# A change to a kernel

A Trainium2 kernel in raw Bass. Each change is traced through the code before it is run; then its result is given, and at the end why.

## The inputs

From the reference program:

~~~python
D_MODEL = 1024
BATCH = 1
SEQ = 512
DEPTH = 2
CHUNK = 64
N_A = max(1, DEPTH // 2)
N_B = DEPTH - N_A
GDN_HEADS = 8
GDN_HEAD_DIM = 128
GDN_WIDTH = GDN_HEADS * GDN_HEAD_DIM
CONV_WIDTH = 4
SB_HEADS = 16
SB_HEAD_DIM = 64
SB_WIDTH = SB_HEADS * SB_HEAD_DIM
Q_BLOCK = 128
EPS = 1e-6
DEPTH_2 = 1
HEAD_DIM = 64
MIX_WIDTH = D_MODEL
FOURIER_WIDTH = MIX_WIDTH // 2
ATTN_WIDTH = MIX_WIDTH - FOURIER_WIDTH
N_FOURIER_GROUPS = FOURIER_WIDTH // HEAD_DIM
N_SLOTS = ATTN_WIDTH // HEAD_DIM
DILATED_CONFIGS = ((128, 1), (512, 4), (2048, 16))
N_CFG = len(DILATED_CONFIGS)
N_ATTN_HEADS = N_SLOTS * N_CFG
QKV_WIDTH = N_ATTN_HEADS * HEAD_DIM
IN_WIDTH = 2 * FOURIER_WIDTH + 3 * QKV_WIDTH + ATTN_WIDTH
SPLIT_POINTS = tuple(int(p) for p in np.cumsum([FOURIER_WIDTH, FOURIER_WIDTH, QKV_WIDTH, QKV_WIDTH, QKV_WIDTH]))
NORM_EPS = 1e-6
MASK_VALUE = -1e30
_drawn_inputs = setup_inputs
def setup_inputs(seed=0):
    out = dict(first_inputs(seed))
    for name, value in second_inputs(seed + 1).items():
        if name != "x":
            out[name + "_2"] = value
    return out
def setup_inputs(seed=0):
    import zlib
    import numpy as np
    out = dict(_drawn_inputs(seed))
    spreads = {}
    factors = {'norm_g': 7.386,
     'b_ada': 2.792,
     'o_gain_a': 8.0,
     'kv_norm_g': 8.0,
     'b_ada_kv': 8.0,
     'k_gain': 8.0,
     'q_gain_b': 8.0,
     'norm_w_2': 6.51,
     'q_norm_w_2': 8.0,
     'k_norm_w_2': 8.0}
    for name, (base, spread) in spreads.items():
        noise = np.random.default_rng([zlib.crc32(name.encode()), seed]).standard_normal(out[name].shape)
        drawn = base * np.exp(spread * noise) if base else spread * noise
        out[name] = __import__('jax').numpy.asarray(drawn.astype(out[name].dtype))
    for name, factor in factors.items():
        out[name] = (out[name] * factor).astype(out[name].dtype)
    return out
~~~

## The kernel

This version passes the check below. Parts that the changes do not touch are left out, as marked.

~~~python
from contextlib import ExitStack
import numpy as np
import concourse.bass as bass
from concourse import mybir
F32 = mybir.dt.float32
F32R = mybir.dt.float32r
BF16 = mybir.dt.bfloat16
I32 = mybir.dt.int32
ALU = mybir.AluOpType
ACT = mybir.ActivationFunctionType
LN_EXP = "natural_log_exp_and_others"
T, D = 512, 1024
KD = D // 128
NT = T // 128
HG, CH = 8, 64
HB = 16
HS, NCLS = 8, 4
EPS = 1e-6
BIG = 1e30
LEVELS = [2, 4, 8, 16, 32]
_C = {}
_at = 0
for _name, _n in (("ident", 128), ("ones", 128), ("onesbd", 128), ("tri", 128), ("half0", 128), ("half1", 128),
                  ("decmask", 128), ("m1t", 128), ("lev", 64 * len(LEVELS)), ("negtri", 128), ("negones", 128), ("strict", 128),
                  ("band", 128), ("eps", 1), ("first32", 1)):
    _C[_name] = (_at, _at + _n)
    _at += _n
N_CST = _at
def constants():
# ... lines 30 to 33 left out
    def put(name, v):
        cst[:, _C[name][0]:_C[name][1]] = v
# ... lines 36 to 38 left out
    put("tri", same & (p <= c))
    put("half0", np.broadcast_to(p < CH, (128, 128)))
    put("half1", np.broadcast_to(p >= CH, (128, 128)))
    put("decmask", np.where(same & (p <= c), 0.0, -BIG))
    put("m1t", (p // 2 == c // 2) & (p < c))
# ... lines 44 to 51 left out
    put("eps", EPS)
    put("first32", p % 32 == 0)
    def dft(n):
        angle = 2 * np.pi * (np.outer(np.arange(n), np.arange(n)) % n) / n
        return np.cos(angle) / np.sqrt(n), np.sin(angle) / np.sqrt(n)
    cs, ss = dft(T)
    dft_t = np.stack([cs, ss], 1).astype(np.float32)
# ... lines 59 to 70 left out
    bias = np.stack([np.where(d[:, None, :] >= 0, -slopes[None, :, None] * d[:, None, :], -BIG)
                     for d in (dist_a, dist_b)])
    return {"cst": cst, "dft_t": dft_t, "dft_d": dft_d, "pick": pick.reshape(8, 512),
            "bias": bias.astype(np.float32)}
def mixer_stack(nc, x, c, norm_g, w_ada, b_ada, w_in_a, conv_w_a, a_log_a, dt_bias_a, o_gain_a, w_out_a,
                kv_norm_g, w_ada_kv, b_ada_kv, w_kv, k_gain, w_in_b, q_gain_b, w_out_b, norm_w_2, w_in_2,
                q_norm_w_2, k_norm_w_2, w_fourier_2, w_out_2, cst, dft_t, dft_d, pick, bias, out):
    ctx = ExitStack()
    with ctx:
        def sb(name, shape, dt=F32, scope=None):
            return (scope or ctx).enter_context(nc.sbuf_tensor(name, shape, dt))
        def sem(name):
            return ctx.enter_context(nc.semaphore(name))
        xT = sb("xT", [128, KD, T])
        raw = sb("raw", [128, 2, 2048])
        cs = sb("cs", [128, N_CST])
        cols1 = sb("cols1", [128, 104])
        cols2 = sb("cols2", [128, 122])
        mods = sb("mods", [128, 64])
        amul = sb("amul", [128, 3, KD])
        cact = sb("cact", [128, KD])
        arow = sb("arow", [128, 256])
        qcol = sb("qcol", [128, 16])
        gt = sb("gt", [128, 16, 32])
        bandbf = sb("bandbf", [128, 2, 128], BF16)
        nmx = sb("nmx", [128, 2, 4, HS])
        sme = sb("sme", [128, 2, 4, HS])
        def C(name):
            return cs[:, _C[name][0]:_C[name][1]]
        ident, ones, onesbd, tri = C("ident"), C("ones"), C("onesbd"), C("tri")
        epsc = C("eps")
        with ExitStack() as scope:
            whi = sb("whi", [128, 2, 2048], F32R, scope)
            wlo = sb("wlo", [128, 2, 2048], F32R, scope)
            with ExitStack() as s2:
                work4 = sb("work4", [128, 4, 512], F32, s2)
                tmpu = sb("tmpu", [128, 2, 512], F32, s2)
                rbuf = sb("rbuf", [128, 2, 512], F32, s2)
            with ExitStack() as s2:
                att = sb("att", [128, 3, 1280], F32, s2)
            with ExitStack() as s2:
                sc2 = sb("sc2", [128, 2, 512], F32, s2)
                p2 = sb("p2", [128, 2, 512], F32, s2)
# ... lines 114 to 128 left out
        hold = sb("hold", [128, 12288])
        assert hold is not None
        with ExitStack() as A:
            with ExitStack() as s2:
# ... lines 133 to 136 left out
            with ExitStack() as s2:
                XT = sb("XT", [128, HG, NT, 128], F32, s2)
# ... lines 139 to 155 left out
            V = sb("V", [128, NT, HG, 128], F32, A)
# ... lines 157 to 184 left out
                gf = sb("gf", [128, 4, T], F32, s2)
                pf = sb("pf", [128, NT, 2, 512], F32, s2)
                dfts = sb("dfts", [128, NT, 2, 512], F32, s2)
                wfs = sb("wfs", [64, 8, 64], F32, s2)
                dds = sb("dds", [64, 2, 128], F32, s2)
                wbd = sb("wbd", [128, 4, 2, 128], F32, s2)
            qB = sb("qB", [128, 8, T], F32, Cc)
            with ExitStack() as s2:
                st8 = sb("st8", [8, 8, T], F32, s2)
            kB = sb("kB", [128, 8, T], F32, Cc)
            with ExitStack() as s2:
                kA = sb("kA", [128, 4, T], F32, s2)
                vA = sb("vA", [128, 5, 512], F32, s2)
            with ExitStack() as s2:
                vB = sb("vB", [128, NCLS, 2, 512], F32, s2)
                picks = sb("picks", [8, 4, 128], F32, s2)
            pad_c = sb("pad_c", [128, 18 * 256], F32, Cc)
            biast = sb("biast", [128, 2, 2, 256], F32, Cc)
            vst = sb("vst", [128, 2, 512], F32, Cc)
        ps = ctx.enter_context(nc.psum_tensor("ps", [128, 8, 512], F32))
        dense = [ps[:, b, :] for b in range(4)]
        modps, modrow = ps[:, 7, 0:64], ps[:, 7, 128:384]
        baps = ps[:, 6, :]
        w2q, w2k, w2v = 1024, 2560, 4096
        blocks = ([(w_in_a[0], 512 * i, "ch") for i in range(6)] + [(w_in_a[0], 3072 + 512 * i, "t") for i in range(2)]
                  + [(w_out_a[0], 512 * i, "ch") for i in range(2)]
                  + [(w_kv, 512 * i, "ch") for i in range(2)] + [(w_kv, 1024 + 512 * i, "t") for i in range(2)]
                  + [(w_in_b[0], 512 * i, "ch") for i in range(4)] + [(w_out_b[0], 512 * i, "ch") for i in range(2)]
                  + [(w_in_2, 0, "ch"), (w_in_2, 512, "ch"), (w_in_2, 5632, "ch"),
                     (w_in_2, w2q, "ch"), (w_in_2, w2k, "ch"), (w_in_2, w2v, "t"),
                     (w_in_2, w2q + 512, "ch"), (w_in_2, w2q + 1024, "ch"),
                     (w_in_2, w2k + 512, "ch"), (w_in_2, w2k + 1024, "ch"),
                     (w_in_2, w2v + 512, "t"), (w_in_2, w2v + 1024, "t")]
                  + [(w_out_2, 512 * i, "t") for i in range(2)])
        (D_QKV, D_Z, D_OUTA, D_KB, D_VB, D_QB, D_ZB, D_OUTB, D_U, D_GF, D_GA, D_QA2, D_KA2, D_VA2, D_QB2, D_KB2, D_VB2,
         D_OUT2) = (0, 6, 8, 10, 12, 14, 16, 18, 20, 21, 22, 23, 24, 25, 26, 28, 30, 32)
        ada = ([(w_ada[0], 512 * i) for i in range(6)] + [(w_ada[1], 512 * i) for i in range(6)]
               + [(w_ada_kv, 512 * i) for i in range(4)])
        EARLY = 4
        order = ([("dense", d) for d in range(D_OUTA)]
                 + [("ada", a) for a in range(EARLY, 16)] + [("dense", d) for d in range(D_OUTA, len(blocks))])
        load_of = {what: r for r, what in enumerate(order)}
        def raw_ch(s):
            return raw[:, s, :].rearrange("p (k n) -> p k n", k=KD)
        def early(u):
            return (ada_a if u < 4 else ada_b)[:, u % 4, :].rearrange("p (k n) -> p k n", k=KD)
        halves = [sum(kind == "t" for _, _, kind in blocks[:d]) for d in range(len(blocks))]
        def unit_used(eng, d, s):
            if blocks[d][2] == "ch":
                eng.wait_ge(dense_full, 4 * d + 2 * s + 2)
            elif s == 0:
                eng.wait_ge(half_done, halves[d] + 1)
            else:
                eng.wait_ge(dense_full, 4 * d + 4)
        def unit(buf, s, kind):
            return buf[:, s, :].rearrange("p (k n) -> p k n", k=KD if kind == "ch" else KD // 2)
        SQ_A, SQ_GDN, SQ_B, SQ_KB, SQ_QB, SQ_C, SQ_QA2, SQ_KA2, SQ_QB2, SQ_KB2 = 0, 8, 24, 32, 40, 48, 56, 60, 64, 72
        G_A, G_GDN, G_B, G_KB, G_QB, G_C, G_QA2, G_KA2, G_QB2, G_KB2 = 0, 1, 17, 18, 26, 34, 35, 39, 43, 51
        def ssbank(g):
            return ps[:, 4 + g % 2, :]
        (cst_loaded, rows_loaded, x_loaded, small_loaded, cols_full, cols_ready, cact_ready, xt_full, xt_ready,
         ada_done, mods_ready, sq_ready, sq_used, ss_read, r_ready, u_ready, hhi_ready, hlo_ready, wba_split,
         ba_full) = (sem(n) for n in (
             "cst_loaded", "rows_loaded", "x_loaded", "small_loaded", "cols_full", "cols_ready", "cact_ready",
             "xt_full", "xt_ready", "ada_done", "mods_ready", "sq_ready", "sq_used", "ss_read", "r_ready", "u_ready",
             "hhi_ready", "hlo_ready", "wba_split", "ba_full"))
        ada_loaded = [sem(f"ada_loaded{u}") for u in range(2 * EARLY)]
        raw_loaded = [sem(f"raw_loaded{s}") for s in range(2)]
        hi_ready, lo_ready, half_done, dense_full = (sem(n) for n in ("hi_ready", "lo_ready", "half_done", "dense_full"))
# ... lines 254 to 271 left out
        (fc_loaded, wf_full, wbd_done, pf_full, pf_done, f_full, yf_done, va_zero, sco_full,
         sco_done, exp_done, pt_full, pt_done, wv_full, n_done, st_full, st_done, mixw_act, mixw_dve, pk_full, mixp_done,
         mixhi_done, mixlo_done, out2_done, stored) = (sem(n) for n in (
             "fc_loaded", "wf_full", "wbd_done", "pf_full", "pf_done", "f_full", "yf_done", "va_zero", "sco_full", "sco_done", "exp_done", "pt_full", "pt_done", "wv_full", "n_done", "st_full",
             "st_done", "mixw_act", "mixw_dve", "pk_full", "mixp_done", "mixhi_done", "mixlo_done", "out2_done", "stored"))
        bf_ready, mixt_done, row_done, mod_full = (sem(n) for n in ("bf_ready", "mixt_done", "row_done", "mod_full"))
        bat_done = sem("bat_done")
        v_moved = [sem(f"v_moved{s}") for s in range(2)]
# ... lines 280 to 283 left out
        def even(ap, b):
            return ap.rearrange("p i (n two b) -> p i n two b", two=2, b=b)[:, :, :, 0, :]
        def odd(ap, b):
            return ap.rearrange("p i (n two b) -> p i n two b", two=2, b=b)[:, :, :, 1, :]
        @block.sync
        def _(sp):
            def raw_free(r, s):
                what, n = order[r - 1]
                sp.wait_ge(ada_done if what == "ada" else lo_ready, 2 * n + s + 1)
            def load(r):
                what, n = order[r]
                for s in range(2):
                    if r:
                        raw_free(r, s)
                    if what == "dense" and blocks[n][2] == "t":
                        w, col, _ = blocks[n]
                        src = w[512 * s:512 * s + 512, col:col + 512].rearrange("(k p) n -> p k n", p=128)
                        dst = unit(raw, s, "t")
                    else:
                        w, col = ada[n] if what == "ada" else blocks[n][:2]
                        src = w[:, col + 256 * s:col + 256 * s + 256].rearrange("(k p) n -> p k n", p=128)
                        dst = raw_ch(s)
                    sp.dma_start(dst, src).then_inc(raw_loaded[s], 16)
            sp.dma_start(xnat[:, :, :], x[0].rearrange("(i p) n -> p i n", p=128)).then_inc(x_loaded, 16)
            for u in range(2 * EARLY):
                sp.dma_start(early(u), w_ada[0][:, 256 * u:256 * u + 256].rearrange("(k p) n -> p k n", p=128)
                             ).then_inc(ada_loaded[u], 16)
            load(0)
            with sp.Fori(1, 6) as i:
                for s in range(2):
                    sp.wait_ge(lo_ready, i * 2 + (s - 1))
                    src = w_in_a[0][:, bass.ds(i * 512 + 256 * s, 256)].rearrange("(k p) n -> p k n", p=128)
                    sp.dma_start(raw_ch(s), src).then_inc(raw_loaded[s], 16)
            for r in range(load_of["dense", 6], len(order)):
                load(r)
            for b in range(2):
                for t in range(NT):
                    sp.wait_ge(out2_done, 4 * b + t + 1)
                    sp.dma_start(out[0, 128 * t:128 * t + 128, 512 * b:512 * b + 512],
                                 qB[:, 4 * b + t, :]).then_inc(stored, 16)
            sp.wait_ge(stored, 16 * 2 * NT)
        @block.gpsimd
        def _(pool):
            def split_lo(d, s):
                pool.wait_ge(hi_ready, 2 * d + s + 1)
                pool.tensor_tensor(wlo[:, s, :], raw[:, s, :], whi[:, s, :].bitcast(F32),
                                   ALU.subtract).then_inc(lo_ready, 1)
# ... lines 331 to 337 left out
            for d in (D_Z, D_Z + 1):
                for s in range(2):
                    split_lo(d, s)
            identb = ident.unsqueeze(1).broadcast_to([128, 4, 128])
            def restore(p, lv, s):
                pool.tensor_copy(yib[:, s, lv % 2, :, :], identb).then_inc(yi_init, 1)
# ... lines 344 to 362 left out
            for t in range(NT):
                z = zs[:, t, :].rearrange("p (h n) -> p h n", h=HG)
                pool.tensor_tensor(z, z, ogain[:, :].unsqueeze(1).broadcast_to([128, HG, 128]),
                                   ALU.mult).then_inc(gz_done, 1)
            pool.wait_ge(gate_act, 9)
            for j in range(1, 2 * NT - 1):
                for g in range(2):
                    hs = slice(4 * g, 4 * g + 4)
                    pool.wait_ge(s_done, 2 * (j - 1) + g + 1)
                    decay = gt[:, 12 + j % 2, 8 * (j // 2) + 4 * g:8 * (j // 2) + 4 * g + 4]
                    pool.tensor_tensor(Sgl[:, hs, :], Sst[:, hs, :], decay.unsqueeze(2).broadcast_to([128, 4, 128]),
                                       ALU.mult).then_inc(sg_done, 1)
            for d in range(D_OUTA, D_OUTB):
# ... lines 376 to 387 left out
        def _(act):
            A = nc.scalar.activation
            def rowdma(dst, src):
                act.dma_start(dst, src).then_inc(rows_loaded, 16)
            def as_rows(v, k):
                return v.rearrange("(r p) -> r p", r=k)
            act.dma_start(cs[:, :], cst).then_inc(cst_loaded, 16)
            rowdma(rows[0:8, 0, :], as_rows(c[0], 8))
# ... lines 396 to 411 left out
            def split_hi(d, s):
                act.wait_ge(raw_loaded[s], 16 * (load_of["dense", d] + 1))
                if d:
                    unit_used(act, d - 1, s)
                A(whi[:, s, :], raw[:, s, :], ACT.Copy).then_inc(hi_ready, 1)
            def square(n, src):
                if n >= 4:
                    act.wait_ge(sq_used, n - 3)
                A(work4[:, n % 4, :], src, ACT.Square).then_inc(sq_ready, 1)
# ... lines 421 to 433 left out
            def root(g, summed, width):
                act.wait_ge(sq_used, summed)
                if g >= 2:
                    r_used(g - 2)
                A(rbuf[:, g % 2, :], ssbank(g), ACT.Ln, scale=1.0 / width, bias=epsc).then_inc(ss_read, 1)
                act.wait_ge(ss_read, g + 1)
                A(rbuf[:, g % 2, :], rbuf[:, g % 2, :], ACT.Exp, scale=-0.5).then_inc(r_ready, 1)
            def norm_hi(n, dst, shift):
                act.wait_ge(u_ready, n + 1)
                if shift is None:
                    A(dst, tmpu[:, n % 2, :], ACT.Copy).then_inc(hhi_ready, 1)
                else:
                    A(dst, tmpu[:, n % 2, :], ACT.Identity, bias=shift).then_inc(hhi_ready, 1)
            act.wait_ge(cols_ready, 1)
            A(cact[:, :], cols1[:, 0:8], ACT.Silu).then_inc(cact_ready, 1)
            nc.scalar.preload_act_table_set(LN_EXP)
            for k in range(KD):
# ... lines 451 to 462 left out
            def qkv_block(i):
                for s in range(2):
                    act.wait_ge(raw_loaded[s], (i + (load_of["dense", 0] + 2)) * 16)
                    act.wait_ge(dense_full, i * 4 + (2 * s + 2))
                    A(whi[:, s, :], raw[:, s, :], ACT.Copy).then_inc(hi_ready, 1)
                    for j in (2 * s, 2 * s + 1):
                        act.wait_ge(conv_done, i * 4 + (j + 1))
                        A(qkvT[:, bass.ds(i * 4 + j, 1), :].rearrange("p a n -> p (a n)"), work4[:, j, :],
                          ACT.Silu).then_inc(silu_done, 1)
# ... lines 472 to 475 left out
            def qk_norms(t0):
                for t in range(t0, t0 + 4):
                    square(SQ_GDN + t, qkvT[:, t, :])
                for t in range(t0, t0 + 4):
                    root(G_GDN + t, SQ_GDN + t + 1, 1)
            def z_silu(b):
                for t in range(NT):
                    act.wait_ge(dense_full, 4 * (D_Z + b) + t + 1)
                    A(zs[:, t, 512 * b:512 * b + 512], dense[t], ACT.Silu).then_inc(zs_done, 1)
# ... lines 485 to 556 left out
            def y_hi(i):
                for g in range(2):
                    n = 2 * i + g
                    act.wait_ge(y_tp, n + 1)
                    A(yA_hi[:, 4 * g:4 * g + 4, 128 * i:128 * i + 128],
                      ps[:, 6 + g, :].rearrange("p (h n) -> p h n", h=4), ACT.Copy).then_inc(yhi_done, 1)
# ... lines 563 to 571 left out
            def next_hi(d, s):
                if d + 1 < len(blocks):
                    split_hi(d + 1, s)
            def out_squares(d, base, n):
                for s in range(2):
                    next_hi(d, s)
                    for j in (2 * s, 2 * s + 1):
                        act.wait_ge(res_done, n + j + 1)
                        square(base + (n + j) % 8, xT[:, (n + j) % 8, :])
# ... lines 581 to 588 left out
            def row_squares(d, sq, src, n):
                for s in range(2):
                    next_hi(d, s)
                    for j in (2 * s, 2 * s + 1):
                        act.wait_ge(kq_done, n + j + 1)
                        square(sq + j, src(j))
            def roots(g, sq):
                for j in range(4):
                    root(g + j, sq + j + 1, 64)
            def copies(d, dst, done, func):
                for s in range(2):
                    next_hi(d, s)
                for j in range(4):
                    act.wait_ge(dense_full, 4 * d + j + 1)
                    A(dst(j), dense[j], func).then_inc(done, 1)
# ... lines 604 to 636 left out
            def head_logs(n):
                a = att[:, n % 3, :]
                act.wait_ge(qk_full, n + 1)
                if n >= 3:
                    act.wait_ge(pv_full, n - 2)
                A(a, logits(n % 2), ACT.Abs).then_inc(abs_done, 1)
                act.wait_ge(abs_done, n + 1)
                A(a, a, ACT.Exp, scale=-1.0).then_inc(e_done, 1)
                act.wait_ge(e_done, n + 1)
                A(a, a, ACT.Ln, bias=1.0).then_inc(l_done, 1)
            def head_weights(n):
                act.wait_ge(sfx_full, n + 1)
                A(att[:, n % 3, :], logits(n % 2), ACT.Exp).then_inc(wt_done, 1)
            def logits(s):
                return ps[:, 3 * s:3 * s + 3, :].rearrange("p b n -> p (b n)")[:, 0:1280]
            def yb_hi(kt):
                act.wait_ge(yb_done, kt + 1)
                A(yB_hi[:, kt, :], ybt[:, kt % 2, :], ACT.Copy).then_inc(ybhi_done, 1)
# ... lines 655 to 679 left out
            def v_tile(n, d, t, moves):
                act.wait_ge(dense_full, 4 * d + t + 1)
                if n >= 2:
                    act.wait_ge(v_moved[n % 2], v_count[n])
                A(vst[:, n % 2, :], dense[t], ACT.Copy).then_inc(v_done, 1)
                act.wait_ge(v_done, 8 + n + 1)
                for dst, src in moves(t, vst[:, n % 2, :]):
                    act.dma_start(dst, src).then_inc(v_moved[n % 2], 16)
            def moves_a(t, src):
                return [(vA[64:128, t, :], src[0:64, :]), (vA[0:64, t + 1, :], src[64:128, :])]
            def moves_b(cfg):
                return lambda t, src: [(vB[32 * t:32 * t + 32, r, cfg, :], src[r:128:4, :]) for r in range(NCLS)]
# ... lines 692 to 706 left out
            def bias_load(grp, hp):
                if hp >= 2:
                    act.wait_ge(sco_done, 32 * grp + 8 * (hp - 1))
                act.dma_start(biast[:, hp % 2, :, :], bias[grp, :, 2 * hp:2 * hp + 2, :]).then_inc(bias_loaded[hp % 2], 16)
# ... lines 711 to 728 left out
            def keep_sum(grp, hp, keep):
                act.wait_ge(wv_full, 16 * grp + 4 * hp + 4)
                A(keep[:, hp, :], ps[:, 6 + hp % 2, :], ACT.Copy).then_inc(n_done, 1)
# ... lines 732 to 777 left out
                act.wait_ge(mixp_done, hp + 1)
                A(mix_hi[:, 4 + hp, :], yst[:, hp % 2, :], ACT.Copy).then_inc(mixhi_done, 1)
            next_hi(D_OUT2, 0)
            next_hi(D_OUT2, 1)
        @block.vector
        def _(dve):
            STT, TT, copy = dve.scalar_tensor_tensor, dve.tensor_tensor, dve.tensor_copy
            dve.wait_ge(cst_loaded, 16)
            copy(bandbf[:, 0, :], ident)
            copy(bandbf[:, 1, :], C("band")).then_inc(bf_ready, 1)
            dve.wait_ge(cols_full, 1)
            copy(cols1[:, :], ps[:, 4, 0:104]).then_inc(cols_ready, 1)
            dve.wait_ge(cols_full, 2)
            copy(cols2[:, :], ps[:, 5, 0:122]).then_inc(cols_ready, 1)
            dve.wait_ge(cols_ready, 2)
            dve.tensor_scalar(qcol[:, 0:1], cols2[:, 121:122], 64.0 ** -0.5, None, ALU.mult).then_inc(bf_ready, 1)
            dve.tensor_scalar(qcol[:, 1:13], cols2[:, 96:108], 64.0 ** -0.5, None, ALU.mult).then_inc(bf_ready, 1)
            dve.wait_ge(wba_split, 1)
            TT(wba_lo[:, :, :], wba[:, :, :], wba_hi[:, :, :].bitcast(F32), ALU.subtract).then_inc(wba_split, 1)
            def ada_row(u):
                dve.wait_ge(ada_done, u + 1)
                copy(arow[:, :], modrow).then_inc(row_done, 1)
            for u in range(8):
                ada_row(u)
            dve.wait_ge(mod_full, 8)
            TT(mods[:, 0:16], modps[:, 0:16], cols1[:, 24:40], ALU.add).then_inc(mods_ready, 1)
            dve.wait_ge(mods_ready, 1)
            STT(amul[:, 0, :], mods[:, 8:16], 1.0, cols1[:, 8:16], ALU.add, ALU.mult).then_inc(mods_ready, 1)
            def norm(n0, g, mul, shift, hi, lo):
                dve.wait_ge(r_ready, g + 1)
                def low(k):
                    dve.wait_ge(hhi_ready, n0 + k + 1)
                    dve.wait_ge(u_ready, n0 + k + 1)
                    if shift is None:
                        TT(lo[:, k, :], tmpu[:, k % 2, :], hi[:, k, :].bitcast(F32), ALU.subtract).then_inc(hlo_ready, 1)
                    else:
                        STT(lo[:, k, :], tmpu[:, k % 2, :], mods[:, shift + k:shift + k + 1],
                            hi[:, k, :].bitcast(F32), ALU.add, ALU.subtract).then_inc(hlo_ready, 1)
                for k in range(KD):
                    if n0 + k >= 2:
                        dve.wait_ge(hlo_ready, n0 + k - 1)
                    STT(tmpu[:, k % 2, :], xT[:, k, :], mul[:, k:k + 1], rbuf[:, g % 2, :],
                        ALU.mult, ALU.mult).then_inc(u_ready, 1)
# ... lines 821 to 825 left out
            def conv_tile(i, j):
                y, src = work4[:, j, :], dense[j]
                def tap(n):
                    return cols2[:, bass.ds(i * 4 + (24 * n + j), 1)]
                dve.wait_ge(dense_full, i * 4 + (j + 1))
                dve.tensor_scalar(y, src, tap(3), None, ALU.mult).then_inc(conv_step, 1)
                for n in (1, 2):
                    dve.wait_ge(conv_step, i * 12 + (3 * j + n))
                    STT(y[:, n:], src[:, 0:T - n], tap(3 - n), y[:, n:], ALU.mult, ALU.add).then_inc(conv_step, 1)
                dve.wait_ge(conv_step, i * 12 + (3 * j + 3))
                STT(y[:, 3:], src[:, 0:T - 3], tap(0), y[:, 3:], ALU.mult, ALU.add).then_inc(conv_done, 1)
# ... lines 837 to 843 left out
            dve.wait_ge(ba_full, 1)
            copy(bat[:, :], ps[0:16, 6, :]).then_inc(bat_done, 1)
            def lengths(t0, t1):
                for t in range(t0, t1):
                    dve.wait_ge(r_ready, G_GDN + t + 1)
                    STT(qkvT[:, t, :], qkvT[:, t, :], 128.0 ** -0.5 if t < HG else 1.0, rbuf[:, (G_GDN + t) % 2, :],
                        ALU.mult, ALU.mult).then_inc(qkn_done, 1)
            dve.wait_ge(silu_done, 24)
            lengths(0, 4)
            def heads(ap):
                return ap.rearrange("p (i h) -> p i h", h=HG)
            ba = baps[:, 0:64].rearrange("p (i n) -> p i n", n=16)
            dve.wait_ge(ba_full, 2)
            dve.wait_ge(small_loaded, 64)
            TT(heads(gt[:, 0, :]), ba[:, :, 8:16], dtb[:, :].unsqueeze(1).broadcast_to([128, NT, HG]),
               ALU.add).then_inc(gate_dve, 1)
            copy(heads(gt[:, 1, :]), ba[:, :, 0:8]).then_inc(gate_dve, 1)
            dve.wait_ge(gate_act, 5)
            STT(gt[:, 15, :], gt[:, 0, :], 0.0, gt[:, 4, :], ALU.max, ALU.add).then_inc(gate_dve, 1)
            dve.wait_ge(gate_dve, 3)
            STT(heads(gt[:, 5, :]), heads(gt[:, 15, :]), -1.0, gt[:, 14, 0:8].unsqueeze(1).broadcast_to([128, NT, HG]),
                ALU.mult, ALU.mult).then_inc(gate_dve, 1)
            dve.tensor_scalar(gt[:, 3, :], gt[:, 3, :], 1.0, None, ALU.add).then_inc(gate_dve, 1)
# ... lines 867 to 871 left out
            dve.wait_ge(gate_pe, 4)
            copy(gt[:, 7, :], baps[:, 64:96]).then_inc(gate_dve, 1)
            dve.wait_ge(gate_dve, 8)
            TT(gt[:, 8, :], baps[:, 96:128], gt[:, 7, :], ALU.subtract).then_inc(gate_dve, 1)
            copy(gt[:, 12, :], baps[:, 128:160]).then_inc(gate_dve, 1)
            copy(gt[:, 13, :], baps[:, 160:192]).then_inc(gate_dve, 1)
            lengths(8, 16)
            rows_left = list(range(8, 32))
            def filler_row():
                if rows_left:
                    ada_row(rows_left.pop(0))
# ... lines 883 to 887 left out
                    def per_token(slot):
                        return heads(gt[:, slot, :])[:, :, h].unsqueeze(2).broadcast_to([128, NT, 128])
# ... lines 890 to 931 left out
            while rows_left:
                ada_row(rows_left.pop(0))
            dve.wait_ge(mod_full, 32)
            TT(mods[:, 16:64], modps[:, 16:64], cols1[:, 40:88], ALU.add).then_inc(mods_ready, 1)
            dve.wait_ge(mods_ready, 3)
            STT(amul[:, 1, :], mods[:, 56:64], 1.0, cols1[:, 88:96], ALU.add, ALU.mult).then_inc(mods_ready, 1)
            STT(amul[:, 2, :], mods[:, 32:40], 1.0, cols1[:, 16:24], ALU.add, ALU.mult).then_inc(mods_ready, 1)
            def gated(i):
                for g in range(2):
                    n = 2 * i + g
                    dve.wait_ge(or_done, 2 * n + 2)
                    dve.wait_ge(gz_done, i + 1)
                    for k in range(4):
                        h = 4 * g + k
                        m = STT(osb[:, h, :], osb[:, h, :], nmx[:, 0, g, k:k + 1], zs[:, i, 128 * h:128 * h + 128],
                                ALU.mult, ALU.mult)
                    m.then_inc(y_done, 1)
            def y_low(i):
                for g in range(2):
                    n = 2 * i + g
                    dve.wait_ge(yhi_done, n + 1)
                    ys = (slice(None), slice(4 * g, 4 * g + 4), slice(128 * i, 128 * i + 128))
                    TT(yA_lo[ys], ps[:, 6 + g, :].rearrange("p (h n) -> p h n", h=4), yA_hi[ys].bitcast(F32),
                       ALU.subtract).then_inc(ylo_done, 1)
            dve.wait_ge(w_evac, HG)
            for j in range(2 * NT):
# ... lines 958 to 965 left out
                if j < 2 * NT - 1:
                    for g in range(2):
# ... lines 968 to 970 left out
                        if j == 0:
                            copy(Sst[:, hs, :], su).then_inc(s_done, 1)
                        else:
                            dve.wait_ge(sg_done, 2 * (j - 1) + g + 1)
# ... lines 975 to 983 left out
            def residual(d, n, gate):
                for j in range(4):
                    m = (n + j) % 8
                    dve.wait_ge(dense_full, 4 * d + j + 1)
                    STT(xT[:, m, :], dense[j], mods[:, gate + m:gate + m + 1], xT[:, m, :],
                        ALU.mult, ALU.add).then_inc(res_done, 1)
# ... lines 990 to 994 left out
            def raw_rows(d, n, dst, classes=False):
                for j in range(4):
                    dve.wait_ge(dense_full, 4 * d + j + 1)
                    if classes:
                        copy(dst(j).rearrange("p (r a) -> p r a", r=NCLS),
                             dense[j].rearrange("p (a r) -> p r a", r=NCLS)).then_inc(kq_done, 1)
                    else:
                        copy(dst(j), dense[j]).then_inc(kq_done, 1)
            def gained(g, n, dst, gain):
                for j in range(4):
                    dve.wait_ge(r_ready, g + j + 1)
                    dve.wait_ge(kq_done, n + j + 1)
                    STT(dst(j), dst(j), gain(j), rbuf[:, (g + j) % 2, :], ALU.mult, ALU.mult).then_inc(kqn_done, 1)
# ... lines 1008 to 1014 left out
            def logits(s):
                return ps[:, 3 * s:3 * s + 3, :].rearrange("p b n -> p (b n)")[:, 0:1280]
            def yb(kt):
                dve.wait_ge(pv_full, 2 * kt + 2)
                if kt == 0:
                    dve.wait_ge(gate_done, 8)
                if kt >= 2:
                    dve.wait_ge(yblo_done, kt - 1)
                TT(ybt[:, kt % 2, :], ps[:, 6 + kt % 2, :], zsT[:, kt, :], ALU.mult).then_inc(yb_done, 1)
            def yb_low(kt):
                dve.wait_ge(ybhi_done, kt + 1)
                dve.wait_ge(yb_done, kt + 1)
                TT(yB_lo[:, kt, :], ybt[:, kt % 2, :], yB_hi[:, kt, :].bitcast(F32), ALU.subtract).then_inc(yblo_done, 1)
# ... lines 1028 to 1059 left out
            def window_scores(grp):
# ... lines 1061 to 1076 left out
                def transposed(n):
                    dve.wait_ge(pt_full, 16 * grp + n + 1)
                    if n >= 2:
                        dve.wait_ge(wv_full, 16 * grp + n - 1)
                    copy(pT2[:, n % 2, :], ps[:, 4 + n % 2, :]).then_inc(pt_done, 1)
                for n in range(16):
                    scores(n)
# ... lines 1084 to 1099 left out
            def mix_low(m, src):
                dve.wait_ge(mixhi_done, m + 1)
                TT(mix_lo[:, m, :], src, mix_hi[:, m, :].bitcast(F32), ALU.subtract).then_inc(mixlo_done, 1)
# ... lines 1103 to 1106 left out
            for b in range(4):
                dve.wait_ge(st_full, b + 1)
                if b < 2:
                    copy(st8[:, b, :], ps[0:8, b, :]).then_inc(st_done, 1)
                else:
                    copy(st8[:, b, :].rearrange("p (a r) -> p r a", r=NCLS),
# ... lines 1113 to 1144 left out
            for b in range(2):
                for t in range(NT):
                    dve.wait_ge(dense_full, 4 * (D_OUT2 + b) + t + 1)
                    copy(qB[:, 4 * b + t, :], dense[t]).then_inc(out2_done, 1)
        @block.tensor
        def _(pe):
            mm = pe.matmul
            def bank_free(d, j):
# ... lines 1153 to 1184 left out
                elif d == D_OUT2:
                    pe.wait_ge(mixp_done, 4)
                else:
                    pe.wait_ge(out2_done, j + 1)
            def three(out, pairs, start=True, stop=True):
                n = 3 * len(pairs)
                for which, (a, b) in enumerate(((0, 0), (0, 1), (1, 0))):
                    for k, (l, r) in enumerate(pairs):
                        at = which * len(pairs) + k
                        last = mm(out, l[a], r[b], start=start and at == 0, stop=stop and at == n - 1)
                return last
            def products_ch(s, m, h):
                hi, lo = unit(whi, s, "ch"), unit(wlo, s, "ch")
                cols = slice(128 * m, 128 * m + 128)
                return three(dense[2 * s + m], [((hi[:, k, cols], lo[:, k, cols]), (h[0][:, k, :], h[1][:, k, :]))
                                                for k in range(KD)])
            def dense_unit(d, s, h, residual=None):
                kind = blocks[d][2]
                pe.wait_ge(lo_ready, 2 * d + s + 1)
                if kind == "ch":
                    for m in range(2):
                        bank_free(d, 2 * s + m)
                        products_ch(s, m, h).then_inc(dense_full, 1)
                    return
                hi, lo = unit(whi, s, "t"), unit(wlo, s, "t")
                for t in range(NT):
# ... lines 1211 to 1213 left out
                    last = three(dense[t], [((h[0][:, 4 * s + k, ts], h[1][:, 4 * s + k, ts]), (hi[:, k, :], lo[:, k, :]))
                                            for k in range(4)], start=s == 0, stop=s == 1)
                    if s == 1 and residual is not None:
                        for c in range(4):
                            last = mm(dense[t][:, 128 * c:128 * c + 128], xT[:, 4 * residual + c, ts], ident,
# ... lines 1219 to 1226 left out
                for m in range(2):
                    bank_free(d, m)
                for k in range(KD):
                    pe.wait_ge(hhi_ready, n0 + k + 1)
                    for m in range(2):
                        cols = slice(128 * m, 128 * m + 128)
                        mm(dense[m], hi[:, k, cols], h[0][:, k, :], start=k == 0, stop=False)
                        mm(dense[m], lo[:, k, cols], h[0][:, k, :], start=False, stop=False)
                for k in range(KD):
                    pe.wait_ge(hlo_ready, n0 + k + 1)
                    for m in range(2):
                        last = mm(dense[m], hi[:, k, 128 * m:128 * m + 128], h[1][:, k, :],
                                  start=False, stop=k == KD - 1)
                        if k == KD - 1:
                            last.then_inc(dense_full, 1)
            def dense_block(d, h):
                for s in range(2):
                    dense_unit(d, s, h)
            def ada_columns(u):
                pe.wait_ge(row_done, u + 1)
                for m in range(2):
                    last = mm(modps[:, 2 * u + m:2 * u + m + 1], arow[:, 128 * m:128 * m + 128], C("first32"),
                              start=True, stop=True)
                last.then_inc(mod_full, 1)
            def ada_unit(a, s):
                u = 2 * a + s
                if u not in (0, 8):
                    ada_columns(u - 1)
                if a < EARLY:
                    pe.wait_ge(ada_loaded[u], 16)
                    src = early(u)
                else:
                    pe.wait_ge(raw_loaded[s], 16 * (load_of["ada", a] + 1))
                    src = raw_ch(s)
                for k in range(KD):
                    last = mm(modrow[32 * (k % 4):32 * (k % 4) + 32, :], cact[:, k:k + 1].broadcast_to([128, 32]),
                              src[:, k, :], start=k < 4, stop=k >= 4)
                last.then_inc(ada_done, 1)
            def sums(n, g, stat, first=True, last=True):
                pe.wait_ge(sq_ready, n + 1)
                if first and g >= 2:
                    pe.wait_ge(ss_read, g - 1)
                mm(ssbank(g), stat, work4[:, n % 4, :], start=first, stop=last).then_inc(sq_used, 1)
            def norm_sums(n0, g, ks):
                for k in ks:
                    sums(n0 + k, g, ones, k == 0, k == KD - 1)
            def head_sums(n0, g0):
                for j in range(4):
                    sums(n0 + j, g0 + j, onesbd)
            pe.wait_ge(cst_loaded, 16)
            pe.wait_ge(rows_loaded, 16 * 13)
            pe.transpose(ps[:, 4, 0:104], rows[0:104, 0, :], ident[0:104, 0:104]).then_inc(cols_full, 1)
            pe.transpose(ps[:, 5, 0:122], rows[0:122, 1, :], ident[0:122, 0:122]).then_inc(cols_full, 1)
            pe.wait_ge(x_loaded, 16)
            pe.wait_ge(cols_ready, 2)
            for k in range(KD):
                if k >= 4:
                    pe.wait_ge(xt_ready, k - 3)
                for i in range(NT):
                    last = pe.transpose(dense[k % 4][:, 128 * i:128 * i + 128], xnat[:, i, 128 * k:128 * k + 128], ident)
# ... lines 1287 to 1291 left out
            for a in range(4):
                for s in range(2):
                    ada_unit(a, s)
            ada_columns(7)
            hA = (hA_hi, hA_lo)
            first_unit(D_QKV, hA, 0)
# ... lines 1298 to 1304 left out
            def gdn_sums(t0):
                for t in range(t0, t0 + 4):
                    sums(SQ_GDN + t, G_GDN + t, ones)
# ... lines 1308 to 1326 left out
            def filler():
                if fill:
                    ada_unit(*fill.pop(0))
            for p in range(HG // 2):
                for s in range(2):
# ... lines 1332 to 1335 left out
                    elif s == 0:
                        pe.wait_ge(w_evac, 2 * p)
                    else:
                        pe.wait_ge(k_evac, 2 * h)
                    for i in range(NT):
# ... lines 1341 to 1347 left out
                    if p == 0:
                        pe.wait_ge(zs_done, 8)
                        pe.wait_ge(ss_read, G_B)
                    else:
                        pe.wait_ge(x_evac, 20 * p)
                    for i in range(NT):
# ... lines 1354 to 1370 left out
                for lv, b in enumerate(LEVELS):
                    for s in range(2):
                        h = 2 * p + s
                        pe.wait_ge(x_evac, 20 * p + (s + 1 if lv == 0 else 2 + 4 * (lv - 1) + 2 * s + 2))
                        if lv == 0:
                            pe.wait_ge(nt_done, h + 1)
# ... lines 1377 to 1413 left out
            def y_transposes(i):
                for g in range(2):
                    n = 2 * i + g
                    pe.wait_ge(y_done, n + 1)
                    if i:
                        pe.wait_ge(ylo_done, n - 1)
                    for k in range(4):
                        last = pe.transpose(ps[:, 6 + g, 128 * k:128 * k + 128], osb[:, 4 * g + k, :], ident)
                    last.then_inc(y_tp, 1)
# ... lines 1423 to 1466 left out
            def out_projection(d, h, n0, g):
                dense_block(d, h)
                dense_unit(d + 1, 0, h)
                norm_sums(n0, g, range(4))
                dense_unit(d + 1, 1, h)
                norm_sums(n0, g, range(4, 8))
# ... lines 1473 to 1495 left out
            def logit_cols(s, at, width):
                return ps[:, 3 * s + at // 512, at % 512:at % 512 + width]
            def qk(n):
                s, kt, rs = n % 2, n // 2, slice(64 * (n % 2), 64 * (n % 2) + 64)
                if n >= 2:
                    pe.wait_ge(wt_done, n - 1)
                for j in (0, 1, 3, 2):
                    last = mm(logit_cols(s, off[j], 512 - 128 * j), kTb[rs, kt, 128 * j:128 * j + 128],
                              qTb[rs, kt, 128 * j:512], start=j != 3, stop=True, skip_group_check=True)
                last.then_inc(qk_full, 1)
            def suffix_sums(n):
                s = n % 2
                pe.wait_ge(nlk_masked, n + 1)
                for j in range(NT):
                    for later in range(j, NT):
                        width = 512 - 128 * later
                        mm(logit_cols(s, off[j] + 128 * (later - j), width), C("negtri" if later == j else "negones"),
                           nlk[:, s, off[later]:off[later] + width], start=False, stop=True, skip_group_check=True)
                    last = mm(logit_cols(s, off[j], 128), bandbf[:, 0, :], bandbf[:, 1, :], start=False, stop=True,
                              skip_group_check=True)
                last.then_inc(sfx_full, 1)
            def weighted(n):
                s, kt, rs = n % 2, n // 2, slice(64 * (n % 2), 64 * (n % 2) + 64)
                pe.wait_ge(wt_done, n + 1)
                if kt >= 2 and n % 2 == 0:
                    pe.wait_ge(yb_done, kt - 1)
                for j in range(NT):
                    last = mm(ps[rs, 6 + kt % 2, 128 * j:512], Vb[:, j, 64 * n:64 * n + 64],
                              att[:, n % 3, off[j]:off[j] + 512 - 128 * j], start=j == 0, stop=True, skip_group_check=True)
                last.then_inc(pv_full, 1)
# ... lines 1526 to 1589 left out
                def transposes(n):
                    pe.wait_ge(exp_done, 32 * grp + 2 * n + 2)
                    if n >= 2 or grp:
                        pe.wait_ge(pt_done, 16 * grp + n - 1)
                    for k in range(4):
                        last = pe.transpose(ps[:, 4 + n % 2, 128 * k:128 * k + 128], p2[:, n % 2, 128 * k:128 * k + 128],
                                            ident)
                    last.then_inc(pt_full, 1)
# ... lines 1598 to 1656 left out
_INS = ['x', 'c', 'norm_g', 'w_ada', 'b_ada', 'w_in_a', 'conv_w_a', 'a_log_a', 'dt_bias_a', 'o_gain_a', 'w_out_a',
        'kv_norm_g', 'w_ada_kv', 'b_ada_kv', 'w_kv', 'k_gain', 'w_in_b', 'q_gain_b', 'w_out_b', 'norm_w_2', 'w_in_2',
        'q_norm_w_2', 'k_norm_w_2', 'w_fourier_2', 'w_out_2']
_TABLES = ['cst', 'dft_t', 'dft_d', 'pick', 'bias']
def kernel(**inputs):
# ... lines 1662 to 1666 left out
    for name in _INS + _TABLES:
        a = np.ascontiguousarray(inputs[name] if name in _INS else tables[name])
        arrays[f"in_{name}_dram"] = a
        args.append(nc.dram_tensor(f"in_{name}_dram", a.shape, F32, kind="ExternalInput").ap())
    args.append(nc.dram_tensor("out_0_dram", (1, T, D), F32, kind="ExternalOutput").ap())
# ... lines 1672 to 1675 left out
~~~

## The check

Each version is built for the chip and then run in the instruction-level simulator with its race detector on. The run must end, and the outputs must be finite and agree with the reference within bounds. A version can fail by a data race, a semaphore race, a deadlock, NaN or inf, wrong values, a read of memory that it has not written, or a refusal by the build. The simulator fills memory that was never written with NaN and refuses most reads of bytes that still belong to an earlier tile.

## Change 1, to the kernel above

~~~diff
--- before.py
+++ after.py
@@ -89,7 +89,7 @@
         mods = sb("mods", [128, 64])
         amul = sb("amul", [128, 3, KD])
         cact = sb("cact", [128, KD])
-        arow = sb("arow", [128, 256])
+        arow = sb("arow", [128, 2, 256])
         qcol = sb("qcol", [128, 16])
         gt = sb("gt", [128, 16, 32])
         bandbf = sb("bandbf", [128, 2, 128], BF16)
@@ -203,7 +203,7 @@
             vst = sb("vst", [128, 2, 512], F32, Cc)
         ps = ctx.enter_context(nc.psum_tensor("ps", [128, 8, 512], F32))
         dense = [ps[:, b, :] for b in range(4)]
-        modps, modrow = ps[:, 7, 0:64], ps[:, 7, 128:384]
+        modps = ps[:, 7, 0:64]
         baps = ps[:, 6, :]
         w2q, w2k, w2v = 1024, 2560, 4096
         blocks = ([(w_in_a[0], 512 * i, "ch") for i in range(6)] + [(w_in_a[0], 3072 + 512 * i, "t") for i in range(2)]
@@ -226,6 +226,8 @@
         load_of = {what: r for r, what in enumerate(order)}
         def raw_ch(s):
             return raw[:, s, :].rearrange("p (k n) -> p k n", k=KD)
+        def modrow(u):
+            return ps[:, 7 if u >= 2 * EARLY else 6 + u % 2, 128:384]
         def early(u):
             return (ada_a if u < 4 else ada_b)[:, u % 4, :].rearrange("p (k n) -> p k n", k=KD)
         halves = [sum(kind == "t" for _, _, kind in blocks[:d]) for d in range(len(blocks))]
@@ -305,6 +307,7 @@
                         dst = raw_ch(s)
                     sp.dma_start(dst, src).then_inc(raw_loaded[s], 16)
             sp.dma_start(xnat[:, :, :], x[0].rearrange("(i p) n -> p i n", p=128)).then_inc(x_loaded, 16)
+            sp.wait_ge(x_loaded, 16)
             for u in range(2 * EARLY):
                 sp.dma_start(early(u), w_ada[0][:, 256 * u:256 * u + 256].rearrange("(k p) n -> p k n", p=128)
                              ).then_inc(ada_loaded[u], 16)
@@ -796,7 +799,7 @@
             TT(wba_lo[:, :, :], wba[:, :, :], wba_hi[:, :, :].bitcast(F32), ALU.subtract).then_inc(wba_split, 1)
             def ada_row(u):
                 dve.wait_ge(ada_done, u + 1)
-                copy(arow[:, :], modrow).then_inc(row_done, 1)
+                copy(arow[:, u % 2, :], modrow(u)).then_inc(row_done, 1)
             for u in range(8):
                 ada_row(u)
             dve.wait_ge(mod_full, 8)
@@ -1245,12 +1248,12 @@
             def ada_columns(u):
                 pe.wait_ge(row_done, u + 1)
                 for m in range(2):
-                    last = mm(modps[:, 2 * u + m:2 * u + m + 1], arow[:, 128 * m:128 * m + 128], C("first32"),
+                    last = mm(modps[:, 2 * u + m:2 * u + m + 1], arow[:, u % 2, 128 * m:128 * m + 128], C("first32"),
                               start=True, stop=True)
                 last.then_inc(mod_full, 1)
             def ada_unit(a, s):
                 u = 2 * a + s
-                if u not in (0, 8):
+                if u > 2 * EARLY:
                     ada_columns(u - 1)
                 if a < EARLY:
                     pe.wait_ge(ada_loaded[u], 16)
@@ -1259,9 +1262,11 @@
                     pe.wait_ge(raw_loaded[s], 16 * (load_of["ada", a] + 1))
                     src = raw_ch(s)
                 for k in range(KD):
-                    last = mm(modrow[32 * (k % 4):32 * (k % 4) + 32, :], cact[:, k:k + 1].broadcast_to([128, 32]),
+                    last = mm(modrow(u)[32 * (k % 4):32 * (k % 4) + 32, :], cact[:, k:k + 1].broadcast_to([128, 32]),
                               src[:, k, :], start=k < 4, stop=k >= 4)
                 last.then_inc(ada_done, 1)
+                if 0 < u < 2 * EARLY:
+                    ada_columns(u - 1)
             def sums(n, g, stat, first=True, last=True):
                 pe.wait_ge(sq_ready, n + 1)
                 if first and g >= 2:
~~~

### Trace

1. Hunks in order.
 - `arow` becomes [128, 2, 256]: SBUF, two slots of 1 KiB per partition.
 - `modrow` leaves the tuple. `modps` stays `ps[:, 7, 0:64]`, bank 7.
 - New `modrow(u)`: bank `7 if u >= 2 * EARLY else 6 + u % 2`, columns 128:384. With EARLY = 4, u = 0, 2, 4, 6 use bank 6; u = 1, 3, 5, 7 and all u from 8 use bank 7.
 - SP: `sp.wait_ge(x_loaded, 16)` before the early weight loads.
 - DVE `ada_row(u)`: `copy(arow[:, u % 2, :], modrow(u)).then_inc(row_done, 1)`.
 - PE `ada_columns(u)`: stationary operand `arow[:, u % 2, ...]`.
 - PE `ada_unit`: the leading `ada_columns(u - 1)` runs only for u > 8. For 0 < u < 8 it follows the unit's own matmuls and their `ada_done` increment.

2. SP wait. `x_loaded` has one printed producer, the DMA of `xnat` just above, with increment 16. The load waits for nothing, so the new wait is met once it lands. PE also waits `x_loaded` at 16 and nothing printed clears it. It delays the early loads and the SP loads behind them; no cycle arises.

3. Operands and space. `arow[:, u % 2, 128 * m:128 * m + 128]` is a [128, 128] fp32 SBUF slice with unit step, as before. The copy moves 256 fp32 values from PSUM to SBUF on VectorE, which is legal. The modrow matmul writes 256 fp32 columns (1 KiB) from column 128 within one 2 KiB bank. SBUF grows by 1 KiB per partition, and allocations are partly left out, so no total can be formed.

4. How many `ada_columns` calls, and in what order? Early loop: u = 0 none; u = 1 gives columns(0); u = 2 gives columns(1); u = 7 gives columns(6). Then the explicit `ada_columns(7)`. That is 8 increments of `mod_full`, as DVE's `dve.wait_ge(mod_full, 8)` wants. In the filler part, u = 8 gives none, u = 9 gives columns(8), u = 31 gives columns(30), as before. The count to 32 rests on a left-out final call that this change does not alter.

5. Can PE and DVE deadlock? At u = 1 PE issues the matmuls, increments `ada_done` to 2, then waits `row_done` >= 1. DVE needs `ada_done` >= 1 for row 0, which unit 0 supplied. At u = 7 PE waits `row_done` >= 7, which needs `ada_done` >= 7, supplied by unit 6. Then columns(7) waits for 8, supplied after unit 7. Each wait needs only work issued earlier.

6. Is an `arow` slot overwritten while PE still reads it? Row 2 writes slot 0 after `ada_done` >= 3, raised by unit 2. The last reader of slot 0 is columns(0), issued inside unit 1's call, before unit 2's matmuls. The Trainium skill (TensorE) states that matmuls start and complete in program order, so unit 2's completion covers columns(0). Row 8 writes slot 0; columns(6) sits in unit 7's call, before unit 8. From u = 9, columns(u - 1) comes before unit u, so the slot is free there as well.

7. Is a `modrow` region overwritten before DVE has copied it? Unit 2 writes bank 6 at 128:384, last read by row 0. Columns(0), issued before unit 2, waited `row_done` >= 1, hence row 0's copy is done. Unit 3 writes bank 7 after columns(1), which waited `row_done` >= 2. Unit 7 follows columns(5), which waited 6, so row 5 is done. Unit 8 follows columns(7), which waited 8. The row data itself is ordered.

8. Accumulation bits. `modrow(u)` uses `start=k < 4`, one start per 32-partition quadrant, then k = 4..7 accumulate. Nothing is issued between those eight. The following `start=True` in `ada_columns` clears bits in bank 7, but only after unit u's group is complete, and clearing leaves data. The modps columns are single-shot. No sum is lost.

9. Which banks are touched at once? The old order was strictly serial on bank 7: columns(u - 1) waited for row u - 1, then unit u wrote, then row u read. Now take the even case u = 2. After unit 2, PE waits `row_done` >= 2, so row 1 (bank 7) is finished, then columns(1) writes bank 7. Meanwhile DVE may run row 2, reading bank 6. Different banks, no conflict.

10. Odd case u = 1. Unit 1 writes `modrow(1)` in bank 7, columns 128:384, and raises `ada_done` to 2. PE then runs `ada_columns(0)`: `pe.wait_ge(row_done, 1)`, then matmuls into `modps[:, 0:1]` and `[:, 1:2]`, bank 7 over all 128 partitions. DVE, after row 0, needs only `dve.wait_ge(ada_done, 2)` for row 1, whose copy reads `modrow(1)` in bank 7 over all 128 partitions. Does anything order row 1's read against columns(0)'s writes? Columns(0) waits for `row_done` 1, not 2. Row 1 waits for `ada_done` 2, raised before columns(0). `mod_full` is first waited on after all eight rows. Nothing orders them.

11. Do they really overlap? If unit 1's weights arrive late, row 0 is long done: unit 1's completion releases row 1, and PE goes straight into columns(0). If they arrive early, row 0's completion both passes PE's wait and frees DVE for row 1. Either way both accesses begin near the same moment. The same pair recurs at u = 3, 5 and 7 (columns 2, 4 and 6 against rows 3, 5 and 7).

12. The columns are disjoint (0:2 against 128:384). Is that enough? The Trainium skill's PSUM page says a TensorE write and a VectorE read of one bank and quadrant at once raise `PSUM_COLLISION` even at disjoint columns, with reads returning wrong data. Both accesses cover all four quadrants, so this is a bank conflict.

13. Remaining places. Bank 6 is later written for `ba_full`; those PE lines are partly left out, but `ada_columns(7)` waited `row_done` 8, so bank 6's row reads are over for anything PE issues after it. `TT(mods[:, 0:16], modps...)` reads bank 7 after `mod_full` 8, all early column writes. The filler from u = 8 keeps the serial order of step 9.

14. Weighing: counts, slots, bits and waits close. The unordered same-bank pair, columns(u - 1) writing `modps` and row u reading `modrow(u)` in bank 7 for odd u < 8, stays open and comes early on every schedule, at u = 1. The forecast is that the detector reports this PSUM bank conflict before any value is compared; the small remaining chance is that it looks only at overlapping bytes.

Verdict before the run: it fails with a data race (chance of passing: 12 in 100).

### Result

The version failed with a data race.

~~~text
PsumBankConflict: PSUM bank conflict (core 0): DVE READ(ps) and the earlier PE WRITE(ps) both use PSUM bank 7, partitions 0-31, and nothing orders them: the earlier instruction is PE instruction #60 and engine DVE is only synchronized with PE instructions through #58.
Prior Instruction I-4133 :  PE Matmult out=[dt.float32@ps_set+3585:[[4096, 128], [1, 1]]] in=[dt.float32@cs_set+1857:[[1858, 128], [1, 1]], dt.float32@arow_set+128:[[512, 128], [1, 128]]] start_tensor_calc=True stop_tensor_calc=True tile_size=(128, 128) tile_position=(0, 0)  update:S[mod_full]++1
Current Instruction I-2380 : DVE TensorCopy wait:S[ada_done]>=2 out=[dt.float32@arow_set+256:[[512, 128], [1, 256]]] in=[dt.float32@ps_set+3712:[[4096, 128], [1, 256]]]  update:S[row_done]++1
~~~

## Trying a fix

Step 10 found it: PE #60 is `ada_columns(0)` writing `modps`, offset 3585, with DVE row 1 reading `modrow(1)` at 3712, both bank 7; DVE is synchronized only through #58. Early rows need banks apart from `modps`; 5 and 6 keep the overlap, whereas extra waits would remove it.

~~~diff
--- before.py
+++ after.py
@@ -228,5 +228,5 @@
             return raw[:, s, :].rearrange("p (k n) -> p k n", k=KD)
         def modrow(u):
-            return ps[:, 7 if u >= 2 * EARLY else 6 + u % 2, 128:384]
+            return ps[:, 7 if u >= 2 * EARLY else 5 + u % 2, 128:384]
         def early(u):
             return (ada_a if u < 4 else ada_b)[:, u % 4, :].rearrange("p (k n) -> p k n", k=KD)
~~~

Early rows alternate between banks 5 and 6, so every early `ada_columns` write in bank 7 is apart from the row copies, at u = 3, 5 and 7 too. Bank 5 held the `cols2` transpose, whose copy PE awaits through `cols_ready`. Group G_A sums in bank 4; bank 5 sums begin at G_GDN, after `ada_columns(7)` waited for all rows. Left-out lines before the early units likely use bank 4 only. Counts and space stay the same. Chance of passing: 92 in 100.

The patched version passed the check.

The run confirms that the conflict is gone and that banks 5 and 6 bring no other fault that the check finds; the patched version was not run on a chip. The patch cures the fault and adds no order: both `arow` slots and the overlap of row copies with PE work stay. It gives up only bank 5 for the early rows. The forecast's "likely use bank 4 only" guesses at left-out lines. The added SP wait was not tested alone.

## Why change 1 failed

The PSUM page of the Trainium skill sets the rule: a TensorE write and a VectorE read of one bank and quadrant must not meet.

Before the change `ada_columns(u - 1)` stood ahead of the unit's matmuls, so `ada_done` at u + 1 covered its writes.

A chip could be affected too (not run): where the two accesses meet in time, the same page reports status 1004 and mostly wrong data for colliding reads.

The trace in hindsight. Steps 10 to 12 decided it, and they hold. Recounted: of the eight early rows in the failing version, four lie in bank 6 and four in bank 7; eight early `mod_full` increments; `arow` growth 1 KiB. The result settles step 14's doubt whether the detector looks only at overlapping bytes: it goes by bank. The recurrence at u = 3, 5 and 7 follows from the code but is not in the message; the patched version, which passed, moves those rows as well. Step 4's final count of 32 and step 13's account of later bank 6 writes rested partly on left-out lines.

To carry over. When a PE write is moved behind the semaphore increment that releases a VectorE read, check whether the two still share a PSUM bank and quadrant; disjoint columns and a second `arow` slot do not separate them.
